# Hybrid block: gated recurrence, indexed top-k attention, gated merge, final norm

A Trainium2 kernel in Tile, and a series of changes to it. Each change is traced through the code, then its result is given.

The kernel runs a block over 512 tokens and 2048 features: projections, a gated recurrence over eight heads handled in pairs by `hgrn_gen`, attention whose mask comes from an index score and `top_gen`, a gated merge, and an output projection with a residual and a norm. Matrix products run on the tensor engine, those of the recurrence in float32 and most others in float32r with operands that `split` has cut into a high and a low half, and some are formed as seven block products by `pair_unit`. Most weights pass through a two-slot `wr` ring, and intermediate results go to DRAM scratch and are read back. Side work is written as Python generators queued in `lanes`, so every `yield` fixes where its instructions fall in the order of the code, and stores are put off through `late` and `flush`. Tile supplies the semaphores and the slots, so a slot passes on only when every access to its earlier tile is done.

## The inputs

The reference program's inputs, by name, type and shape:

~~~text
x: float32 [1, 512, 2048]
norm_w: float32 [1, 2048]
w_in: float32 [1, 2048, 10128]
lb_table: float32 [2, 1024]
gnorm_a: float32 [1, 128]
q_norm_w: float32 [1, 512]
kv_norm_w: float32 [1, 256]
w_uq: float32 [1, 512, 1024]
w_qidx: float32 [1, 512, 2048]
w_ukv: float32 [1, 256, 2048]
kidx_norm_w: float32 [1, 128]
kidx_norm_b: float32 [1, 128]
w_pa: float32 [1, 1024, 2048]
w_pb: float32 [1, 1024, 2048]
w_out: float32 [1, 2048, 2048]
rel_bias: float32 [32, 8]
final_norm_w: float32 [2048]
~~~

## The kernel

This version passes the check below. Parts that the changes do not touch are left out, as marked.

~~~python
import math
from collections import deque
from contextlib import ExitStack
from types import SimpleNamespace
import numpy as np
import concourse.bass as bass
import concourse.tile as tile
from concourse import mybir
from concourse._compat import with_exitstack
import concourse._compat as _compat
def _quiet(msg, *args, **kwargs):
    kwargs.pop("level", None)
_compat.warn_once_per_call_stack = _quiet
_compat.log.warn_once_per_call_stack = _quiet
try:
    bass.log.warn_once_per_call_stack = _quiet
except Exception:
    pass
F32 = mybir.dt.float32
FR = mybir.dt.float32r
AF = mybir.ActivationFunctionType
OP = mybir.AluOpType
PSUM = bass.MemoryType.PSUM
DRAM = bass.MemoryType.DRAM
U8 = mybir.dt.uint8
T, D = 512, 2048
NK = D // 128
H, HD = 8, 128
EPS = 1e-6
NEG = -1e30
GONE = -3e38
WCAP = 1024
STILL, MOVED, RANK = 16, 48, 16
EVEN = 2
MO = (0, 128, 384, 768)
@with_exitstack
def hybrid_block(ctx, tc, x, w_in, w_uq, w_qidx, w_ukv, w_pa, w_pb, w_out, rel_bias, final_norm_w,
                 x_t, w_first, w_norm, w_cols, c_ident, c_levels, c_buckets, c_flip, out):
    nc = tc.nc
    V, A, G, PE, SP = nc.vector, nc.scalar, nc.gpsimd, nc.tensor, nc.sync
# ... lines 41 to 43 left out
    const = ctx.enter_context(tc.tile_pool(name="const", bufs=1))
    wpool = ctx.enter_context(tc.tile_pool(name="weights", bufs=3))
    xpool = ctx.enter_context(tc.tile_pool(name="xt", bufs=1))
    mmp = ctx.enter_context(tc.tile_pool(name="mmp", bufs=4, space=PSUM))
    sdp = ctx.enter_context(tc.tile_pool(name="sdp", bufs=4, space=PSUM))
    dram = ctx.enter_context(tc.tile_pool(name="scratch", bufs=1, space=DRAM))
    ctx.enter_context(tc.manual_schedule())
    def bank(name):
        return sdp.tile([128, 512], F32, name=name, tag="sd")
    def split(hi, lo, src):
        A.activation(hi, src, AF.Copy)
        V.tensor_tensor(lo, src, hi.bitcast(F32), op=OP.subtract)
    def mm3(ps, lh, ll, rh, rl, first, last):
        PE.matmul(ps, lh, rh, start=first, stop=False, skip_group_check=True)
        PE.matmul(ps, lh, rl, start=False, stop=False, skip_group_check=True)
        PE.matmul(ps, ll, rh, start=False, stop=last, skip_group_check=True)
    def mm(ps, l, r, first, last):
        PE.matmul(ps, l, r, start=first, stop=last, skip_group_check=True)
    ones_r = const.tile([128, 128], FR, name="ones_r")
    ones = ones_r.bitcast(F32)
    cols = const.tile([128, 32], F32, name="cols")
    eps = cols[:, 31:32]
    G.memset(eps, EPS)
    lb = const.tile([128, H], F32, name="lb")
    oml = const.tile([128, H], F32, name="oml")
    widx = const.tile([128, 4, 16], F32, name="widx")
    wc = const.tile([128, 16], F32, name="wc")
    c_qw, c_kvw, c_iw, c_ib, c_gw = cols[:, 16:20], cols[:, 20:22], cols[:, 22:23], cols[:, 23:24], cols[:, 24:25]
    ya_d = dram.tile([2, H, 128, T], F32, name="ya_d")
    yb_d = dram.tile([2, H, 128, T], F32, name="yb_d")
    t5_d = dram.tile([2, H, 384], F32, name="t5_d")
    gate_d = dram.tile([48, 128, T], F32, name="gate_d")
    bh_d = dram.tile([H, 128, 256], F32, name="bh_d")
    m21_d = dram.tile([2, 128, 8, 256], F32, name="m21_d")
    ckv_d = dram.tile([2, 128, T], F32, name="ckv_d")
    cq_d = dram.tile([4, 128, T], F32, name="cq_d")
    v_d = dram.tile([128, 4, 256], F32, name="v_d")
    qf_d = dram.tile([2, 4, 128, T], F32, name="qf_d")
    pools = {}
    def enter(name, side=None, space=None):
        cm = tc.tile_pool(name=name, bufs=1, side=side, reuse_waits="tile")
        pools[name] = (cm, cm.__enter__())
        return pools[name][1]
    def leave(name):
        pools.pop(name)[0].__exit__(None, None, None)
    R = SimpleNamespace(load=0.0)
# ... lines 90 to 92 left out
    def load(i):
        parts, kc, n = specs[i][:3]
        t = wpool.tile([128, WCAP], F32, name="wr", bufs=2)
        v = t[:, :kc * n].rearrange("p (k n) -> p k n", k=kc)
        for lo, hi, src in parts:
            SP.dma_start(v[:, :, lo:hi], src.rearrange("(k p) n -> p k n", p=128))
        raws[i] = t
    def load_ahead():
        while issued[0] < min(issued[1] + 2, len(specs)):
            load(issued[0])
            issued[0] += 1
    def weight_places(at):
        return [wpool.tile([128, WCAP + 64], FR, name=name)[:, at:at + WCAP] for name in ("wh", "wl")]
    def pair_sums(t, at):
        b = t.rearrange("p (q n) -> p q n", q=4)
        sv = R.g.tile([128, 4, 256], F32, name="sv", bufs=R.sv)
# ... lines 109 to 112 left out
        bh = R.g.tile([128, 3, 256], FR, name="bh", bufs=3)
        bl = R.g.tile([128, 3, 256], FR, name="bl", bufs=3)
# ... lines 115 to 120 left out
    def prep(i, ahead=3):
        while issued[1] < min(i + ahead, len(specs)):
# ... lines 123 to 134 left out
            if len(specs[j]) > 3 and isinstance(specs[j][3], str):
                both = R.s2.tile([128, 2, WCAP], FR, name="wk", tag=specs[j][3])
# ... lines 137 to 144 left out
    def flush():
        for f in late[0]:
            f()
        late[0], late[1] = late[1], []
# ... lines 149 to 158 left out
    def drain(name):
        lane = lanes[name]
        while lane:
            for _ in lane[0]:
                pass
            lane.popleft()
    jobs, hg = [], {}
    def feat_job(src, col, ntile, nk, kc, rhs, evac, before=None, width=T, after=None, place=0,
# ... lines 167 to 171 left out
        def run():
            if before:
                before()
            ps = [mmp.tile([128, T], F32, name="acc")[:, 0:width] for _ in range(ntile)]
# ... lines 176 to 193 left out
    def x_places(name):
        two = xpool.tile([128, 8, T], FR, name=f"{name}2")
        return [xpool.tile([128, 4, T], FR, name=f"{name}{k}") for k in range(2)] + [two[:, 0:4, :], two[:, 4:8, :]]
    xh, xl = x_places("xh"), x_places("xl")
    def x_rhs(k):
        return xh[k // 4][:, k % 4, :], xl[k // 4][:, k % 4, :]
    xs_h, xs_l = [], []
    def start():
# ... lines 202 to 205 left out
        for k in range(8):
            if k in (EVEN, EVEN + 1):
                R.x.tile([128, STILL if k == EVEN else 64 - STILL], F32, name=f"gap{k}")
            R.xt.append(R.x.tile([128, 2, T], F32, name=f"xt{k}", tag=f"sh{k}"))
            if k < 6:
                xs_l.append(R.x.tile([128, 4, 256], FR, name=f"sl{k}", tag=f"sl{k}"))
            else:
                R.dg = R.x.tile([128, 1024], F32, name=f"dg{k}", tag=f"sl{k}")
# ... lines 214 to 219 left out
        sums = p0.tile([128, 2, T], F32, name="sums")
        def load_x(k, i=None):
            n = slice(0, 2) if i is None else slice(i, i + 1)
            SP.dma_start(R.xt[k][:, n, :], x_t[:, 2 * k + n.start:2 * k + n.stop, :])
        def load_w(c):
            k0, k1 = parts[c]
            wr.append(p0.tile([128, 4, 272], F32, name="fr", bufs=3))
            SP.dma_start(wr[c][:, 0:k1 - k0, :], w_first[:, k0:k1, :])
# ... lines 228 to 235 left out
        def load_group(c):
            load_x(2 * c - 2)
            load_w(c)
            load_x(2 * c - 1)
        load_group(2)
        heat_src = p0.tile([128, 128], F32, name="rows")
# ... lines 242 to 244 left out
        warm = mmp.tile([128, T], F32, name="acc")
# ... lines 246 to 248 left out
        accs = [pool.tile([128, T], F32, name="pf", tag=tag)[:, 0:272] for pool, tag in pools4]
        squares = {}
        def square(k):
            squares[k] = p0.tile([128, 2, T], F32, name="sq", bufs=3)
            A.activation(squares[k], R.xt[k], AF.Square)
        def add(k):
            if k:
                V.tensor_tensor(sums, squares.pop(0) if k == 1 else sums, squares.pop(k), op=OP.add)
# ... lines 257 to 264 left out
        for c, (k0, k1) in enumerate(parts):
            n = slice(0, k1 - k0)
            wh.append(p0.tile([128, 4, 272], FR, name="fh", bufs=3))
            wl.append(p0.tile([128, 4, 272], FR, name="fl", bufs=3))
# ... lines 269 to 295 left out
    def stats():
# ... lines 297 to 304 left out
        v = hg[0, "v"] = R.v0.tile([128, 4, 256], F32, name="hv")
# ... lines 306 to 308 left out
    def spread():
        ps = bank("st")
        PE.matmul(ps, ones, R.dg[:, 128:640], start=True, stop=True)
        A.activation(R.row, ps, AF.Copy)
    def normal(k):
        for i in range(2):
            y = R.xt[k][:, i, :]
            V.scalar_tensor_tensor(y, y, wc[:, 2 * k + i:2 * k + i + 1], R.row, op0=OP.mult, op1=OP.mult)
    def renew(k, low):
        s = slice(2 * (k % 2), 2 * (k % 2) + 2)
        hi, lo = (a[k // 2][:, s, :] for a in (xh, xl))
        if low:
            V.tensor_tensor(lo, R.xt[k], hi.bitcast(F32), op=OP.subtract)
        else:
            A.activation(hi, R.xt[k], AF.Copy)
    def open_branches():
# ... lines 325 to 327 left out
        R.M = R.s.tile([128, 1280], F32, name="M")
        R.ckh = R.s.tile([128, 2, T], FR, name="ckh")
        R.ckl = R.s.tile([128, 2, T], FR, name="ckl")
        R.ident = R.s.tile([128, 128], F32, name="ident")
        R.levels = R.s.tile([128, 6, 32], U8, name="levels")
        SP.dma_start(R.ident, c_ident)
        lev = R.q.tile([128, 6, 32], F32, name="lev", tag="bf")
# ... lines 335 to 337 left out
        R.ckv = R.i.tile([128, 2, T], F32, name="ckv")
# ... lines 339 to 341 left out
    def t5_gen():
        rb = R.i.tile([128, H], F32, name="rb")
        rbs = [R.i.tile([128, H], FR, name=f"rb{i}") for i in "hl"]
        oh = R.i.tile([128, 384], FR, name="oh")
        tl = R.i.tile([H, 384], F32, name="tl")
        ts = [R.i.tile([H, 384], FR, name=f"tl{i}", tag=f"sum{i}") for i in "hl"]
        flip = R.i.tile([128, 128], FR, name="flip")
        far = R.i.tile([H, 1], F32, name="far")
        G.memset(rb, 0.0)
        SP.dma_start(rb[0:32], rel_bias)
        raw = R.i.tile([128, 512], F32, name="nt", bufs=2)
# ... lines 353 to 355 left out
        yield
        A.activation(oh, raw[:, 0:384], AF.Copy)
        A.activation(flip, raw[:, 384:], AF.Copy)
        split(*rbs, rb)
        yield
        ps = bank("t5")
        for i, r in enumerate(rbs):
            mm(ps[:H, :384], r, oh, i == 0, i == 1)
        V.tensor_copy(far, ps[:H, 0:1])
        V.tensor_scalar(tl, ps[:H, :384], far, None, op0=OP.subtract)
        split(*ts, tl)
        for i in range(2):
            late[1].append(lambda i=i: SP.dma_start(t5_d[i], ts[i].bitcast(F32)))
        for _ in range(3):
            yield
        for h in range(0, H, 2):
            bf = R.i.tile([128, 2, 2, 256], FR, name="bf")
# ... lines 373 to 377 left out
            ps = bank("t5")
            for i in range(2):
                mm(ps, flip, bf[:, i].rearrange("p h c -> p (h c)"), i == 0, i == 1)
            e = R.i.tile([128, 2, 256], F32, name="nt", bufs=2)
            V.tensor_copy(e, ps.rearrange("p (h c) -> p h c", h=2))
            late[1].append(lambda h=h, e=e: SP.dma_start(bh_d[h:h + 2].rearrange("h p c -> p h c"), e))
            yield
    def lb_gen():
        mx = R.i.tile([128, H], F32, name="mx")
        V.tensor_tensor(mx, cols[:, 0:8], cols[:, 8:16], op=OP.max)
        V.tensor_sub(lb, cols[:, 0:8], mx)
        V.tensor_sub(oml, cols[:, 8:16], mx)
        A.activation(lb, lb, AF.Exp)
        A.activation(oml, oml, AF.Exp)
        V.tensor_add(oml, lb, oml)
        V.reciprocal(oml, oml)
        V.tensor_tensor(lb, lb, oml, op=OP.mult)
        V.tensor_scalar(oml, lb, -1.0, 1.0, op0=OP.mult, op1=OP.add)
        yield
    def cq_evac(j0):
        def evac(c, ps):
            t = R.cq[:, j0 + c, :]
            A.activation(t, ps, AF.Copy)
            late[1].append(lambda: SP.dma_start(cq_d[j0 + c], t))
        return evac
    def kx_evac(c, ps):
        V.tensor_tensor(R.kx[:, 0, :], ps, R.row, op=OP.mult)
    def ckv_evac(c, ps):
        t = R.g.tile([128, 2, 256], F32, name=f"c{c}").rearrange("p a b -> p (a b)")
        A.activation(t, ps, AF.Copy)
        late[1].append(lambda: SP.dma_start(ckv_d[c], t))
    def rstd_row(ps, width, r=None):
        r = R.i.tile([128, T], F32, name="rr") if r is None else r
        A.activation(r, ps, AF.Ln, bias=eps, scale=1.0 / width)
        A.activation(r, r, AF.Exp, scale=-0.5)
        return r
    def q_sums(j0):
        for j in (j0, j0 + 1):
            s = R.i.tile([128, T], F32, name="nsq", bufs=2)
            A.activation(s, R.cq[:, j, :], AF.Square)
            if j == 0:
                R.qs = R.i.tile([128, T], F32, name="qs")
# ... lines 420 to 427 left out
        sh = R.i.tile([128, T], FR, name="sumh")
        sl = R.i.tile([128, T], FR, name="suml")
# ... lines 430 to 433 left out
        ps = bank("ns")
        mm(ps, ones_r, sh, True, False)
        mm(ps, ones_r, sl, False, True)
        rstd_row(ps, 512, R.rq)
        yield
    def q_rows():
        for j0 in (0, 2):
            for _ in range(3):
                yield
            ts = [R.g.tile([128, 2, 256], F32, name=f"c{i}").rearrange("p a b -> p (a b)") for i in range(2)]
            for i, t in enumerate(ts):
                SP.dma_start(t, cq_d[j0 + i])
            yield
            for i, t in enumerate(ts):
                V.scalar_tensor_tensor(t, t, c_qw[:, j0 + i:j0 + i + 1], R.rq, op0=OP.mult, op1=OP.mult)
                A.activation(R.cqh[:, j0 + i, :], t, AF.Copy)
                yield
                V.tensor_tensor(R.cql[:, j0 + i, :], t, R.cqh[:, j0 + i, :].bitcast(F32), op=OP.subtract)
            yield
            yield
    def norm_gen(raw, n, w, hi, lo):
        ss = []
        for j in range(n):
            ss.append(R.i.tile([128, T], F32, name="nsq", bufs=2))
            A.activation(ss[j], raw[:, j, :], AF.Square)
            if j:
                V.tensor_add(ss[j], ss[j - 1], ss[j])
        yield
        sh = R.i.tile([128, T], FR, name="sumh")
        sl = R.i.tile([128, T], FR, name="suml")
        split(sh, sl, ss[-1])
        yield
        yield
        ps = bank("ns")
        mm(ps, ones_r, sh, True, False)
        mm(ps, ones_r, sl, False, True)
        r = rstd_row(ps, n * 128)
        yield
        ts = [R.i.tile([128, T], F32, name="nt", bufs=2) for _ in range(n)]
        for j in range(n):
            V.scalar_tensor_tensor(ts[j], raw[:, j, :], w[:, j:j + 1], r, op0=OP.mult, op1=OP.mult)
        yield
        for j in range(n):
            split(hi[:, j, :], lo[:, j, :], ts[j])
        yield
    def kidx_gen():
        def spread(src):
            sh = R.i.tile([128, T], FR, name="sumh")
            sl = R.i.tile([128, T], FR, name="suml")
            split(sh, sl, src)
            yield
            yield
            ps = bank("ns")
            mm(ps, ones_r, sh, True, False)
            mm(ps, ones_r, sl, False, True)
            return ps
        ps = yield from spread(R.kx[:, 0, :])
        t = R.i.tile([128, T], F32, name="nt", bufs=2)
        V.scalar_tensor_tensor(t, ps, -1.0 / 128, R.kx[:, 0, :], op0=OP.mult, op1=OP.add)
        s = R.i.tile([128, T], F32, name="nsq", bufs=2)
        A.activation(s, t, AF.Square)
        yield
        ps = yield from spread(s)
        r = rstd_row(ps, 128)
        yield
        V.scalar_tensor_tensor(t, t, c_iw, r, op0=OP.mult, op1=OP.mult)
        V.tensor_scalar(t, t, c_ib, None, op0=OP.add)
        split(R.kih, R.kil, t)
        yield
    IDX_SCALE = 16 ** -0.5 * 128 ** -0.5
    waiting = []
    def qidx_evac(h0):
        def evac(c, ps):
            qh = R.q.tile([128, 384], FR, name="qih", bufs=3)
            ql = R.q.tile([128, 384], FR, name="qil", bufs=3)
            split(qh, ql, ps)
            if len(waiting) > 1:
                lanes["misc"].append(waiting.pop(0))
            waiting.append(idx_gen(h0 + c, qh, ql))
        return evac
    def idx_gen(h, qh, ql):
# ... lines 515 to 519 left out
        r = R.q.tile([128, 1280], F32, name="relu", bufs=2)
        for b in (3, 2, 1):
            m = slice(MO[b], MO[b] + b * 128 + 128)
            A.activation(r[:, m], place[b], AF.Relu, scale=IDX_SCALE)
        for b in (3, 2, 1):
            m = slice(MO[b], MO[b] + b * 128 + 128)
            w = widx[:, b, h:h + 1]
            if h == 0:
                V.tensor_scalar(R.M[:, m], r[:, m], w, None, op0=OP.mult)
            else:
                V.scalar_tensor_tensor(R.M[:, m], r[:, m], w, R.M[:, m], op0=OP.mult, op1=OP.add)
        yield
    def top_gen():
        credit = 0.0
        V.memset(R.M[:, 0:128], 0.0)
        for b in range(4):
            V.memset(R.M[0:64, MO[b] + b * 128 + 64:MO[b] + b * 128 + 128], NEG)
        for b in (1, 2, 3):
            m = R.M[:, MO[b]:MO[b] + b * 128 + 128]
            for i in range(16):
                while credit <= 0:
                    yield
                    credit += 2.7 - R.load
                credit -= 0.4 + 0.27 * (b + 1)
                m8 = R.s.tile([128, 8], F32, name="m8", bufs=2)
                V.max(m8, m)
                V.match_replace(m, m8, m, GONE)
                if i == 15:
                    V.tensor_scalar(m, m, -2e38, NEG, op0=OP.is_gt, op1=OP.mult)
    def place(p, shape, dtype, name, tag):
        if p == 1 or tag not in ("hf", "hq"):
            return R.h.tile(shape, dtype, name=name, tag=tag)
        return R.i.tile(shape, dtype, name=name, tag=f"{tag}{p or 3}")
    def load_v(p):
        v = hg[p, "v"] = R.v.tile([128, 4, 256], F32, name="hv", bufs=2)
        SP.dma_start(v, v_d)
    def ai_job(p, raw=False):
        at = len(specs)
        c0 = 2048 + p * 256
        for k in range(0, NK, 4):
            specs.append(([(0, 256, w_in[k * 128:(k + 4) * 128, c0:c0 + 256])], 4, 256, MOVED))
        def run():
            steps = {5: stats, 7: spread, 9: lambda: normal(0), 11: lambda: (normal(1), normal(2)),
                     13: lambda: normal(3), 15: lambda: (normal(4), normal(5))}
            ps = [mmp.tile([128, T], F32, name="acc") for _ in range(2)]
# ... lines 565 to 578 left out
            if raw:
                v = R.i.tile([128, 4, 256], F32, name="sv", bufs=2)
# ... lines 581 to 585 left out
            v = hg[p, "v"] = R.v.tile([128, 4, 256], F32, name="hv", bufs=2)
# ... lines 587 to 589 left out
    def renew_pair(k, then):
        renew(k, False)
        for j in then:
            normal(j)
        renew(k, True)
    def af_evac(p):
        def evac(c, ps):
            if c == 0:
                hg[p, "f"] = place(p, [128, 2, T], F32, "hf", "hf")
            A.activation(hg[p, "f"][:, c, :], ps, AF.Sigmoid)
            forget(p, c)
        return evac
    def forget(p, c):
        f, h = hg[p, "f"][:, c, :], 2 * p + c
        A.activation(f, f, AF.Identity, bias=lb[:, h:h + 1], scale=oml[:, h:h + 1])
    def early_load(p):
        for i, n in enumerate("qf"):
            hg[p, n] = place(p, [128, 2, T], F32, "h" + n, "h" + n)
            SP.dma_start(hg[p, n], qf_d[i, 2 * p - 4:2 * p - 2].rearrange("f p t -> p f t"))
    def early_gen():
        for p in (3, 2):
# ... lines 611 to 615 left out
            if p == 3:
                early_load(2)
    def aq_evac(p):
        def evac(c, ps):
            if c == 0:
                hg[p, "q"] = place(p, [128, 2, T], F32, "hq", "hq")
            A.activation(hg[p, "q"][:, c, :], ps, AF.Silu)
            if c == 1:
                lanes["hgrn"].append(hgrn_gen(p))
        return evac
    def hgrn_gen(p):
        f, q = (hg[p, n] for n in "fq")
        gate = R.h.tile([128, 2, T], F32, name="hg")
        SP.dma_start(gate, gate_d[2 * p:2 * p + 2].rearrange("f p t -> p f t"))
        S = R.h.tile([128, 8, 128], F32, name="hS")
        near = R.h.tile([128, 8, 32], F32, name="hnear")
        G.memset(near, 0.0)
        qk = R.h.tile([128, 2, 2, T], F32, name="hqk")
        R.load = 1.3
        A.activation(qk[:, 1], f, AF.Copy, bias=1.0, scale=-1.0)
        V.tensor_tensor(qk[:, 0], q, f, op=OP.mult)
        q0, tot = (a.rearrange("p c t -> p (c t)") for a in (q, f))
        q, k = qk[:, 0], qk[:, 1]
        qf, kf = (a.rearrange("p c t -> p (c t)") for a in (q, k))
        yield
        for _ in range({2: 1, 0: 1, 1: 1}.get(p, 0)):
            yield
        def scores(l, ps):
            m = max(32, 1 << l >> 1)
            for n in range(8):
                for h in range(0, 128, m if l < 6 else 2 * m):
                    s = n * 128 + h
                    t = s if l < 6 else s + m
                    mm(ps[h:h + m, n * m:n * m + m], kf[:, s:s + m], (qf if l else q0)[:, t:t + m], True, True)
        def decay(l):
            m = 1 << (l - 1)
            nb = 1024 // (2 * m)
            x = bass.AP(tensor=qf.tensor, offset=qf.offset + m, ap=[qf.ap[0], [1024 - m, 2], [2 * m, nb], [1, m]])
            tv = tot.rearrange("p (n a) -> p a n", a=2)
            V.tensor_tensor(x, x, tv[:, :, :, None].to_broadcast([128, 2, nb, m]), op=OP.mult)
            nt = R.h.tile([128, nb], F32, name=f"tot{l}", tag=f"tot{l % 2}")
            V.tensor_tensor(nt, tv[:, 0, :], tv[:, 1, :], op=OP.mult)
            return nt
        def take(l, ps):
            V.copy_predicated(near, R.levels[:, l:l + 1, :].to_broadcast([128, 8, 32]),
                              ps[:, 0:256].rearrange("p (n t) -> p n t", n=8))
        for l in range(1, 8):
            R.load = (0, 2.9, 2.2, 2.0, 1.9, 1.8, 1.5, 1.4)[l]
            if l == 4:
                G.memset(S, 0.0)
# ... lines 666 to 675 left out
            else:
                m = 1 << (l - 1)
                for h in range(0, 128, 2 * m):
                    A.activation(S[h:h + m, :, h + m:h + 2 * m],
                                 ps[h:h + m, 0:8 * m].rearrange("p (n t) -> p n t", n=8), AF.Copy)
            if l == 6:
                for h in range(0, 128, 32):
                    A.activation(S[h:h + 32, :, h:h + 32], near[h:h + 32], AF.Copy)
            yield
        R.load = 0.0
        if p == 1:
            yield
        kd = R.h.tile([128, 2, 3, 128], F32, name="hkd")
        for c in range(2):
            pt = bank("hkt")
            for j in range(3):
                PE.transpose(pt[:, j * 128:(j + 1) * 128], k[:, c, j * 128:(j + 1) * 128], R.ident)
            A.activation(kd[:, c], pt[:, :384].rearrange("p (j t) -> p j t", j=3), AF.Copy)
        yield
        while (p, "v") not in hg:
            yield
        R.load = 1.4
        v = hg[p, "v"]
        st = R.h.tile([128, 2, 3, 128], F32, name="hst")
        for c in range(2):
            pp = bank("hp")
            for j in range(3):
                mm(pp[:, j * 128:(j + 1) * 128], kd[:, c, j, :], v[:, j, c * 128:(c + 1) * 128],
                   j == 0, True)
            A.activation(st[:, c, 0, :], pp[:, 0:128], AF.Copy)
            for j in (1, 2):
                V.scalar_tensor_tensor(st[:, c, j, :], st[:, c, j - 1, :],
                                       tot[:, c * 4 + j:c * 4 + j + 1],
                                       pp[:, j * 128:(j + 1) * 128], op0=OP.mult, op1=OP.add)
        yield
        sq = k
        zs = []
        o = place(p, [128, 2, T], F32, "ho", "hf")
        for c in range(2):
            po = bank("ho")
            for j in range(4):
                sl = slice(j * 128, (j + 1) * 128)
                mm(po[:, sl], v[:, j, c * 128:(c + 1) * 128], S[:, 4 * c + j, :], j == 0, j == 0)
                if j:
                    mm(po[:, sl], st[:, c, j - 1, :], q[:, c, sl], False, True)
            A.activation(o[:, c], po, AF.Copy, scale=128 ** -0.5)
            A.activation(sq[:, c], po, AF.Square, scale=128 ** -0.5)
        R.load = 0.0
        yield
        for c in range(2):
            zs.append((place(p, [128, T], FR, "hzh", ("hkd", "hst")[c]),
                       place(p, [128, T], FR, "hzl", ("hq", "hS")[c])))
            split(*zs[c], sq[:, c])
        R.load = 1.4
        yield
        R.load = 0.0
        for c in range(2):
            ps = bank("hz")
            mm(ps, ones_r, zs[c][0], True, False)
            mm(ps, ones_r, zs[c][1], False, True)
            A.activation(sq[:, c], ps, AF.Ln, bias=eps, scale=1.0 / 128)
        A.activation(sq, sq, AF.Exp, scale=-0.5)
        yield
        R.load = 1.4
        for c in range(2):
            V.scalar_tensor_tensor(o[:, c], o[:, c], c_gw, gate[:, c], op0=OP.mult, op1=OP.mult)
        yield
        R.load = 1.2
        V.tensor_tensor(sq, sq, o, op=OP.mult)
        yield
        R.load = 1.3
        for c in range(2):
            y = [place(p, [128, T], FR, f"hy{i}", (("hkd", "hst"), ("hq", "hS"))[i][c]) for i in range(2)]
            split(*y, sq[:, c])
            for i in range(2):
                late[1].append(lambda y=y[i], i=i, h=2 * p + c: SP.dma_start(ya_d[i, h], y.bitcast(F32)))
        yield
    at_ = {}
    def uq_evac(p):
        def evac(c, ps):
            if c == 0:
                at_[p, "q"] = [R.a.tile([128, 2, T], FR, name=f"aq{i}") for i in range(2)]
            hi, lo = (a[:, c, :] for a in at_[p, "q"])
            A.activation(hi, ps, AF.Copy, scale=128 ** -0.5)
            V.scalar_tensor_tensor(lo, ps, 128 ** -0.5, hi.bitcast(F32), op0=OP.mult, op1=OP.subtract)
        return evac
    def ukv_job(p):
        at = len(specs)
        specs.append(([(0, 512, w_ukv[0:256, p * 512:(p + 1) * 512])], 2, 512))
        def run():
            drain("att")
            prep(at)
            wh, wl = halves.pop(at)
            kt = at_[p, "k"] = [R.a.tile([128, 2, T], FR, name=f"ak{i}") for i in range(2)]
            v = at_[p, "v"] = [R.a.tile([128, 4, 256], FR, name=f"av{i}") for i in range(2)]
            for c in range(2):
                ps = mmp.tile([128, T], F32, name="acc")
# ... lines 773 to 777 left out
            for t2 in range(2):
                ps = mmp.tile([128, T], F32, name="acc")
# ... lines 780 to 790 left out
    def att_bias(h):
        bh = R.a.tile([128, 256], F32, name="bh")
        SP.dma_start(bh, bh_d[h])
        at_[h, "g"] = R.a.tile([128, T], F32, name="ag", bufs=2)
        SP.dma_start(at_[h, "g"], gate_d[8 + h])
        MB = R.a.tile([128, 4, 256], F32, name="MB")
        G.tensor_tensor(MB[:, 0, 128:], R.M[:, 0:128], bh[:, 128:], op=OP.add)
        for b in (1, 2, 3):
            e = MO[b] + (b + 1) * 128
            G.tensor_tensor(MB[:, b, :], R.M[:, e - 256:e], bh, op=OP.add)
        return MB
    def att_scores(p, c, MB):
        (qh, ql), (kh, kl) = at_[p, "q"], at_[p, "k"]
        bA, bB, bC = bank("lA"), bank("lB"), bank("lC")
        place = {3: bA, 2: bB[:, 0:384], 0: bB[:, 384:512], 1: bC[:, 0:256]}
        for b in (3, 2, 0, 1):
            s, n = slice(b * 128, (b + 1) * 128), slice(0, (b + 1) * 128)
            mm3(place[b], qh[:, c, s], ql[:, c, s], kh[:, c, n], kl[:, c, n], True, True)
        P = R.a.tile([128, 1280], F32, name="P")
        mx = R.a.tile([128, 6], F32, name="mx", bufs=2)
        sm = R.a.tile([128, 4], F32, name="sm", bufs=2)
        def add_max(o, i0, i1, init, acc):
            V.tensor_tensor_reduce(o, i0, i1, scale=1.0, scalar=init, op0=OP.add, op1=OP.max,
                                   accum_out=acc)
        for b in (3, 2, 0, 1):
            n, o = (b + 1) * 128, MO[b]
            init = GONE
            if b >= 2:
                init = mx[:, 2 + b:3 + b]
                add_max(P[:, o:o + n - 256], place[b][:, 0:n - 256], R.M[:, o:o + n - 256], GONE, init)
            w = min(n, 256)
            add_max(P[:, o + n - w:o + n], place[b][:, n - w:n], MB[:, b, 256 - w:], init, mx[:, b:b + 1])
        V.tensor_scalar(mx[:, 0:4], mx[:, 0:4], -1.0, None, op0=OP.mult)
        blocks = [P[:, MO[b]:MO[b] + (b + 1) * 128] for b in range(4)]
        yield
        yield
        for b in (3, 2, 0, 1):
            A.activation(blocks[b], blocks[b], AF.Exp, bias=mx[:, b:b + 1], accum_out=sm[:, b:b + 1])
        if p == 0:
            yield
        V.reciprocal(sm, sm)
        for b in (3, 2, 0, 1):
            V.tensor_scalar(blocks[b], blocks[b], sm[:, b:b + 1], None, op0=OP.mult)
        return blocks
    PT_AT = (0, 512, 1024, 896)
    def att_turn(blocks):
        bk = [bank("tA"), bank("tB"), bank("tC")]
        hi = R.a.tile([128, 1280], FR, name="PT")
        for kt in range(4):
            for b in range(kt, 4):
                o = PT_AT[kt] + (b - kt) * 128
                PE.transpose(bk[o // 512][:, o % 512:o % 512 + 128],
                             blocks[b][:, kt * 128:kt * 128 + 128], R.ident)
        lo = R.a.tile([128, 1280], FR, name="P")
        for i, o in enumerate((0, 512, 1024)):
            s = slice(o, min(o + 512, 1280))
            split(hi[:, s], lo[:, s], bk[i][:, 0:s.stop - o])
        return hi, lo
    def att_values(p, c, PT):
        vh, vl = at_[p, "v"]
        po = bank("po")
        for kt in range(4):
            n = (4 - kt) * 128
            f, s = slice(c * 128, (c + 1) * 128), slice(PT_AT[kt], PT_AT[kt] + n)
            mm3(po[:, kt * 128:], vh[:, kt, f], vl[:, kt, f], PT[0][:, s], PT[1][:, s], kt == 0, kt == 3)
        h = 2 * p + c
        y = at_.pop((h, "g"))
        V.tensor_tensor(y, po, y, op=OP.mult)
        if p < 3:
            hl = [R.a.tile([128, T], FR, name=f"ay{i}") for i in range(2)]
            split(*hl, y)
            for i in range(2):
                late[1].append(lambda i=i: SP.dma_start(yb_d[i, h], hl[i].bitcast(F32)))
        else:
            split(*(R.yb[i][1][:, h - 4, :] for i in range(2)), y)
    def att_gen(p):
        def rest(n):
            for _ in range(n + (p > 0)):
                yield
        while lanes["top"]:
            yield
        MB = att_bias(2 * p)
        yield
        yield
        P = yield from att_scores(p, 0, MB)
        MB = att_bias(2 * p + 1)
        yield from rest(3)
        PT = att_turn(P)
        yield from rest(2)
        att_values(p, 0, PT)
        P = yield from att_scores(p, 1, MB)
        yield from rest(3)
        PT = att_turn(P)
# ... lines 884 to 886 left out
    def open_norms():
        R.c = enter("ranks", side="right")
        R.cqh = R.c.tile([128, 4, T], FR, name="cqh")
        R.cql = R.c.tile([128, 4, T], FR, name="cql")
        R.r = enter("raws", side="right")
        R.kih = R.r.tile([128, T], FR, name="kih")
        R.kil = R.r.tile([128, T], FR, name="kil")
        R.rq = R.r.tile([128, T], F32, name="rq")
        R.i = enter("norms", side="right")
        R.cq = R.i.tile([128, 4, T], F32, name="cq")
        R.kx = R.i.tile([128, 1, T], F32, name="kx")
    def open_pairs():
# ... lines 899 to 904 left out
        R.g.tile([128, STILL], F32, name="gap")
        R.sv, R.at = 2, STILL
    def pair_gen():
        yield
        yield
        for k in range(8):
            a11, a21, a12, a22 = (R.xt[k][:, i, j:j + 256] for i in (0, 1) for j in (0, 256))
            d = R.i.tile([128, 4, 256], F32, name="sv", bufs=2)
# ... lines 913 to 917 left out
            xs_h.append(R.x.tile([128, 4, 256], FR, name=f"sh{k}", tag=f"sh{k}"))
            if k >= 6:
                xs_l.append(R.x.tile([128, 4, 256], FR, name=f"sl{k}", tag=f"sl{k}"))
# ... lines 921 to 929 left out
    PRODUCTS = ((0, 0), (2, 1), (5, 4), (4, 5), (3, 3), (1, 6), (6, 2))
    def pair_specs(src, cols, n, even=-1):
        for k in range(n):
            parts = [(i * 256, i * 256 + 256, src[k * 256:(k + 1) * 256, c:c + 256]) for i, c in enumerate(cols)]
            if cols[1] == cols[0] + 256:
                parts = [(0, 512, src[k * 256:(k + 1) * 256, cols[0]:cols[0] + 512])]
            specs.append((parts, 2, 512, "pair", k == even))
    def pair_unit(at, n, rhs, evac, tokens_out=False, ahead={}):
        pools7 = [(mmp, "acc"), (sdp, "sd")] * 3 + [(mmp, "acc")]
        ps = [pool.tile([128, 2, 256], F32, name="pp", tag=tag) for pool, tag in pools7]
# ... lines 940 to 954 left out
    def pair_job(src, cols, n, rhs, evac):
        at = len(specs)
        pair_specs(src, cols, n)
        jobs.append(lambda: pair_unit(at, n, rhs, evac))
    def pair_evac(dst, fn):
        def evac(ps):
            p1, p2, p6, p7, p5, p3, p4 = ps
            c11, c12, c21, c22 = (R.g.tile([128, 2, 256], F32, name=f"c{i}") for i in range(4))
            A.activation(c11, p1, AF.Copy)
            V.tensor_tensor(c12, p6, c11, op=OP.add)
            V.tensor_tensor(c11, p2, c11, op=OP.add)
            V.tensor_tensor(c21, p7, c12, op=OP.add)
            V.tensor_tensor(c12, p5, c12, op=OP.subtract)
            V.tensor_tensor(c22, p5, c21, op=OP.subtract)
            V.tensor_tensor(c12, p3, c12, op=OP.add)
            V.tensor_tensor(c21, p4, c21, op=OP.add)
            for c, f, t in ((c12, 0, 0), (c22, 0, 256), (c11, 1, 0), (c21, 1, 256)):
                def store(c=c, f=f, t=t):
                    A.activation(c, c, fn[f])
                    late[1].append(lambda: SP.dma_start(dst[f][:, :, t:t + 256].rearrange("f p t -> p f t"), c))
                late[1].append(store)
        return evac
    def gate_pair(j):
        fn = AF.Silu if j < 16 else AF.Sigmoid
        pair_job(w_in, [GATE_COL[j], GATE_COL[j] + 256], NK // 2, x_pair,
                 pair_evac([gate_d[j:j + 2], gate_d[j + 2:j + 4]], [fn, fn]))
    GATE_COL = [3072 + j * 128 for j in range(8)] + [5008 + j * 128 for j in range(8)]
    GATE_COL += [6032 + j * 128 for j in range(32)]
    def gate_job(j0, after):
        def evac(c, ps):
            g = R.u.tile([128, T], F32, name="gs", bufs=4)
            A.activation(g, ps, AF.Sigmoid)
            late[1].append(lambda: SP.dma_start(gate_d[j0 + c], g))
        feat_job(w_in, GATE_COL[j0], 4, NK, 2, x_rhs, evac, after=after)
    jobs.append(lambda: enter("top", side="right").tile([128, 8], F32, name="gap"))
# ... lines 990 to 1012 left out
    def close_pairs():
        for _ in range(3):
            flush()
        leave("pairs")
        leave("sums")
# ... lines 1018 to 1022 left out
    def end_index():
        lanes["misc"].extend(waiting)
        drain("misc")
        leave("idx")
        leave("raws")
        R.h = enter("hgrn", side="right")
        lanes["hgrn"].extend((hgrn_gen(3), hgrn_gen(2)))
        lanes["norm"].append(norm_gen(R.ckv, 2, c_kvw, R.ckh, R.ckl))
        lanes["t5"].append(t5_gen())
    def open_att():
        drain("norm")
        drain("t5")
        while len(lanes["hgrn"]) > 1:
            for _ in lanes["hgrn"].popleft():
                pass
        flush()
        flush()
        leave("norms")
        R.a = enter("att")
    def af_aq(p):
        feat_job(w_in, 1024 + p * 256, 2, NK, 4, x_rhs, af_evac(p))
        feat_job(w_in, p * 256, 2, NK, 4, x_rhs, aq_evac(p))
    def uqkv(p):
        feat_job(w_uq, p * 256, 2, 4, 4, c_rhs, uq_evac(p), place=RANK)
        ukv_job(p)
    jobs.append(end_index)
# ... lines 1049 to 1056 left out
    def load_y(y, src, h0, h1):
        for h in range(h0, h1, 2):
            for i in range(2):
                SP.dma_start(y[i][h // 4][:, h % 4:h % 4 + 2, :].bitcast(F32),
                             src[i, h:h + 2].rearrange("h p t -> p h t"))
    R.ya, R.yb = ([[], []] for _ in range(2))
    def take_x(y, g):
        for i, a in enumerate(("xh", "xl")):
            n = 4 if g < 2 else 8
            t = xpool.tile([128, n, T], FR, name=f"y{a[1]}", tag=f"{a}{g}")
            y[i].extend(t[:, j:j + 4, :] for j in range(0, n, 4))
# ... lines 1068 to 1077 left out
    def y_rhs(name):
        return lambda k: tuple(y[k // 4][:, k % 4, :] for y in getattr(R, name))
# ... lines 1080 to 1082 left out
    def load_gates(i, j0):
        for j in range(i + j0, i + j0 + 2):
            mg[j] = R.u.tile([128, T], F32, name="mg", bufs=6)
            SP.dma_start(mg[j], gate_d[j])
    def pa_evac(j0):
        def evac(c, ps):
            g = mg.pop(16 + j0 + c)
            V.tensor_tensor(g, ps, g, op=OP.mult)
            late[1].append(lambda: SP.dma_start(gate_d[16 + j0 + c], g))
        return evac
# ... lines 1093 to 1109 left out
    def merge_pair(k, u0, u1):
        mh, ml = (R.m.tile([128, 3, 256], FR, name=f"m{i}{k}") for i in "hl")
        last = [R.u.tile([128, 256], FR, name=f"m21{i}") for i in "hl"]
        pool, tag = (xpool, ("xh0", "xh1", "xl0", "xl1")[k]) if k < 4 else (R.s2, f"so{k}")
        sums = pool.tile([128, 2, 4, 256], FR, name=f"so{k}", tag=tag)
        a11, a21, a12, a22 = (u[:, j:j + 256] for u in (u0, u1) for j in (0, 256))
        two = u1.rearrange("p (a t) -> p a t", a=2)
        d = R.v0.tile([128, 4, 256], F32, name="hv")
# ... lines 1118 to 1137 left out
    def pb_evac(j0):
        us = []
        def evac(c, ps):
            j = j0 + c
            g, u = mg.pop(32 + j), mg.pop(16 + j)
            V.tensor_tensor(g, ps, g, op=OP.mult)
            V.tensor_tensor(u, u, g, op=OP.add)
            us.append(u)
            if c:
                lanes["misc"].append(merge_pair(j0 // 2, *us))
        return evac
# ... lines 1149 to 1162 left out
    def out_job():
# ... lines 1164 to 1169 left out
        def run():
            two = [xpool.tile([128, 2, D], F32, name=f"o{t}", tag=tag) for t, tag in enumerate(("xh2", "xl2"))]
            os = [two[t // 2][:, t % 2, :] for t in range(4)]
            def block_evac(c0):
                def evac(ps):
                    p1, p2, p6, p7, p5, p3, p4 = ps
                    c = R.v0.tile([128, 4, 256], F32, name="hv")
                    one, u2 = c[:, 0:2, :], c[:, 2:4, :]
                    u3 = R.g.tile([128, 544], F32, name="u3")[:, :512].rearrange("p (f n) -> p f n", f=2)
                    def part(t0, f0, in0, in1, op):
                        V.tensor_tensor(two[t0 // 2][:, :, c0 + f0:c0 + f0 + 256], in0, in1, op=op)
                    A.activation(one, p1, AF.Copy)
                    V.tensor_tensor(u2, p6, one, op=OP.add)
                    part(0, 256, p2, one, OP.add)
                    V.tensor_tensor(u3, p7, u2, op=OP.add)
                    V.tensor_tensor(u2, p5, u2, op=OP.subtract)
                    part(2, 0, p5, u3, OP.subtract)
                    part(0, 0, p3, u2, OP.add)
                    part(2, 256, p4, u3, OP.add)
                return evac
            a21, xr, fw = [], [], []
            def load_a21():
                for i in range(2):
                    a21.append(xpool.tile([128, 8, 256], FR, name=f"a21{i}", tag=f"xh{i}"))
                for k in (0, 4):
                    for i in range(2):
                        SP.dma_start(a21[i][:, k:k + 4, :].bitcast(F32), m21_d[i, :, k:k + 4, :])
            def load_rest(t, pool, **kw):
                xr.append(pool.tile([128, D], F32, **kw)[:, 0:1536])
                SP.dma_start(xr[t], x2[t * 128:(t + 1) * 128, 0:1536])
            def load_ends():
                load_rest(0, xpool, name="xr0", tag="xl1")
                fw.append(xpool.tile([128, D], F32, name="fw", tag="xl0"))
                SP.dma_start(fw[0], final_norm_w[None, :].to_broadcast([128, D]))
# ... lines 1204 to 1213 left out
            ss = R.o.tile([128, 4, 3], F32, name="ss")
            r = R.o.tile([128, 4], F32, name="rfin")
# ... lines 1216 to 1224 left out
            def rest(t):
                o = os[t][:, 0:1536]
                V.tensor_tensor(o, o, xr[t], op=OP.add)
                junk = R.o.tile([128, 1536], mybir.dt.bfloat16, name="junk")
                A.activation(junk, o, AF.Square, accum_out=ss[:, t, 0:1])
            ps = [pool.tile([128, T], F32, name="acc", tag=tag)
# ... lines 1231 to 1251 left out
            def weigh(t):
                V.tensor_tensor(os[t][:, 0:1536], os[t][:, 0:1536], fw[:, 0:1536], op=OP.mult)
            def residual(t, i):
# ... lines 1255 to 1257 left out
                junk = R.o.tile([128, 256], F32, name="junk2", bufs=2)
# ... lines 1259 to 1327 left out
_INS = ['x', 'w_in', 'w_uq', 'w_qidx', 'w_ukv', 'w_pa', 'w_pb', 'w_out', 'rel_bias', 'final_norm_w']
_OUTS = [((1, 512, 2048), 'float32')]
def kernel(**inputs):
# ... lines 1331 to 1335 left out
    def rows(*names):
        return np.concatenate([np.asarray(inputs[n], np.float32).reshape(-1, 128) for n in names])
    def by_partition(a):
        return a.reshape(NK, 128, -1).transpose(1, 0, 2)
# ... lines 1340 to 1345 left out
    for name, a in given:
        a = np.ascontiguousarray(a)
        arrays[f"in_{name}_dram"] = a
        args.append(nc.dram_tensor(f"in_{name}_dram", a.shape, mybir.dt.from_np(a.dtype),
                                   kind="ExternalInput").ap())
    for i, (shape, dtype) in enumerate(_OUTS):
        dt = mybir.dt.from_np(np.dtype(dtype))
        args.append(nc.dram_tensor(f"out_{i}_dram", shape, dt, kind="ExternalOutput").ap())
# ... lines 1354 to 1358 left out
~~~

## The check

Each version is built for the chip and then run in the instruction-level simulator with its race detector on. The run must end, and the outputs must be finite and agree with the reference within bounds. A version can fail by a data race (a PSUM bank conflict among them), a semaphore race, a deadlock, NaN or inf, wrong values, a read of memory that it has not written, or a refusal by the build. The simulator fills memory that was never written with NaN and refuses most reads of bytes that still belong to an earlier tile. Tile gives a tile its slot at its first write; tiles of one tag take their slots in the order in which the code first writes them, while other ready work may be reordered; a deadlock over slots is found when the kernel is built.

## Change 1, to the kernel above

This one passes the check and is taken as given; a later change starts from it.

~~~diff
--- before.py
+++ after.py
@@ -738,14 +738,16 @@
         yield
         R.load = 1.4
         for c in range(2):
-            V.scalar_tensor_tensor(o[:, c], o[:, c], c_gw, gate[:, c], op0=OP.mult, op1=OP.mult)
+            V.scalar_tensor_tensor(q[:, c], o[:, c], c_gw, gate[:, c], op0=OP.mult, op1=OP.mult)
+        hg[p, "out"] = True
         yield
         R.load = 1.2
-        V.tensor_tensor(sq, sq, o, op=OP.mult)
+        V.tensor_tensor(sq, sq, q, op=OP.mult)
         yield
         R.load = 1.3
+        both = place(p, [128, 2, T], FR, "hyl", "hS")
         for c in range(2):
-            y = [place(p, [128, T], FR, f"hy{i}", (("hkd", "hst"), ("hq", "hS"))[i][c]) for i in range(2)]
+            y = [place(p, [128, T], FR, "hyh", ("hkd", "hst")[c]), both[:, c, :]]
             split(*y, sq[:, c])
             for i in range(2):
                 late[1].append(lambda y=y[i], i=i, h=2 * p + c: SP.dma_start(ya_d[i, h], y.bitcast(F32)))
@@ -869,7 +871,7 @@
                 yield
         while lanes["top"]:
             yield
-        MB = att_bias(2 * p)
+        MB = at_.pop("MB") if p else att_bias(0)
         yield
         yield
         P = yield from att_scores(p, 0, MB)
@@ -879,6 +881,8 @@
         yield from rest(2)
         att_values(p, 0, PT)
         P = yield from att_scores(p, 1, MB)
+        if p < 3:
+            at_["MB"] = att_bias(2 * p + 2)
         yield from rest(3)
         PT = att_turn(P)
         yield from rest(2)
@@ -1032,9 +1036,8 @@
     def open_att():
         drain("norm")
         drain("t5")
-        while len(lanes["hgrn"]) > 1:
-            for _ in lanes["hgrn"].popleft():
-                pass
+        while (0, "out") not in hg:
+            next(lanes["hgrn"][0])
         flush()
         flush()
         leave("norms")
~~~

## Change 2, to the kernel above

This one passes the check and is taken as given; a later change starts from it.

~~~diff
--- before.py
+++ after.py
@@ -641,12 +641,21 @@
         for _ in range({2: 1, 0: 1, 1: 1}.get(p, 0)):
             yield
         def scores(l, ps):
-            m = max(32, 1 << l >> 1)
+            m = 1 << l >> 1
+            w = max(32, m)
             for n in range(8):
-                for h in range(0, 128, m if l < 6 else 2 * m):
+                for h in range(0, 128, w if l < 6 else 2 * w):
                     s = n * 128 + h
-                    t = s if l < 6 else s + m
-                    mm(ps[h:h + m, n * m:n * m + m], kf[:, s:s + m], (qf if l else q0)[:, t:t + m], True, True)
+                    if l == 0:
+                        o, r = ps[h:h + 32, n * 32:n * 32 + 32], q0[:, s:s + 32]
+                    elif l < 6:
+                        o = ps[h:h + 32, n * 16:n * 16 + 16]
+                        r = qf[:, s:s + 32].rearrange("p (b a t) -> p a b t", a=2, t=m)[:, 1]
+                    else:
+                        g = h + m * (n % 2)
+                        o = ps[g:g + m, n // 2 * m:n // 2 * m + m]
+                        r = qf[:, s + m:s + 2 * m]
+                    mm(o, kf[:, s:s + w], r, True, True)
         def decay(l):
             m = 1 << (l - 1)
             nb = 1024 // (2 * m)
@@ -657,8 +666,16 @@
             V.tensor_tensor(nt, tv[:, 0, :], tv[:, 1, :], op=OP.mult)
             return nt
         def take(l, ps):
-            V.copy_predicated(near, R.levels[:, l:l + 1, :].to_broadcast([128, 8, 32]),
-                              ps[:, 0:256].rearrange("p (n t) -> p n t", n=8))
+            if l == 0:
+                V.copy_predicated(near, R.levels[:, 0:1, :].to_broadcast([128, 8, 32]),
+                                  ps[:, 0:256].rearrange("p (n t) -> p n t", n=8))
+                return
+            m = 1 << (l - 1)
+            b = 16 // m
+            mask = R.levels[:, l:l + 1, :].rearrange("p n (b a t) -> p n a b t", a=2, t=m)[:, :, 1]
+            V.copy_predicated(near.rearrange("p n (b a t) -> p n a b t", a=2, t=m)[:, :, 1],
+                              mask.to_broadcast([128, 8, b, m]),
+                              ps[:, 0:128].rearrange("p (n b t) -> p n b t", n=8, t=m))
         for l in range(1, 8):
             R.load = (0, 2.9, 2.2, 2.0, 1.9, 1.8, 1.5, 1.4)[l]
             if l == 4:
@@ -676,8 +693,10 @@
             else:
                 m = 1 << (l - 1)
                 for h in range(0, 128, 2 * m):
-                    A.activation(S[h:h + m, :, h + m:h + 2 * m],
-                                 ps[h:h + m, 0:8 * m].rearrange("p (n t) -> p n t", n=8), AF.Copy)
+                    for e in range(2):
+                        g = h + m * e
+                        A.activation(S[h:h + m, e::2, h + m:h + 2 * m],
+                                     ps[g:g + m, 0:4 * m].rearrange("p (n t) -> p n t", n=4), AF.Copy)
             if l == 6:
                 for h in range(0, 128, 32):
                     A.activation(S[h:h + 32, :, h:h + 32], near[h:h + 32], AF.Copy)
@@ -733,8 +752,7 @@
             ps = bank("hz")
             mm(ps, ones_r, zs[c][0], True, False)
             mm(ps, ones_r, zs[c][1], False, True)
-            A.activation(sq[:, c], ps, AF.Ln, bias=eps, scale=1.0 / 128)
-        A.activation(sq, sq, AF.Exp, scale=-0.5)
+            A.activation(sq[:, c], ps, AF.Abs_reciprocal_sqrt, bias=eps, scale=1.0 / 128)
         yield
         R.load = 1.4
         for c in range(2):
@@ -879,6 +897,8 @@
         yield from rest(2)
         att_values(p, 0, PT)
         P = yield from att_scores(p, 1, MB)
+        if p < 3:
+            at_["MB"] = att_bias(2 * p + 2)
         yield from rest(3)
         PT = att_turn(P)
         yield from rest(2)
~~~

## Change 3, to the kernel above

~~~diff
--- before.py
+++ after.py
@@ -738,14 +738,16 @@
         yield
         R.load = 1.4
         for c in range(2):
-            V.scalar_tensor_tensor(o[:, c], o[:, c], c_gw, gate[:, c], op0=OP.mult, op1=OP.mult)
+            V.scalar_tensor_tensor(q[:, c], o[:, c], c_gw, gate[:, c], op0=OP.mult, op1=OP.mult)
+        hg[p, "out"] = True
         yield
         R.load = 1.2
-        V.tensor_tensor(sq, sq, o, op=OP.mult)
+        V.tensor_tensor(sq, sq, q, op=OP.mult)
         yield
         R.load = 1.3
+        both = place(p, [128, 2, T], FR, "hyl", "hS")
         for c in range(2):
-            y = [place(p, [128, T], FR, f"hy{i}", (("hkd", "hst"), ("hq", "hS"))[i][c]) for i in range(2)]
+            y = [place(p, [128, T], FR, "hyh", ("hkd", "hst")[c]), both[:, c, :]]
             split(*y, sq[:, c])
             for i in range(2):
                 late[1].append(lambda y=y[i], i=i, h=2 * p + c: SP.dma_start(ya_d[i, h], y.bitcast(F32)))
~~~

The change writes the gated output of `hgrn_gen` into `q` instead of `o`, sets `hg[p, "out"]`, and keeps both low halves in one `hS` tile. Two things are to be checked: whether all matmul reads of `q` precede the gated write, and whether `hzl`, `both` and the next pair's `S` follow each other in `hS` with all reads and late stores of each emitted before the next write.

`q` is `qk[:, 0]`. Its last matmul reads are `mm(po[:, sl], st[:, c, j - 1, :], q[:, c, sl], False, True)`, emitted for both `c` three yields before the gated write. After that write only `V.tensor_tensor(sq, sq, q, op=OP.mult)` reads `q`, and `sq` is `qk[:, 1]`, a separate half. The product is still `o * c_gw * gate * sq`, and nothing after it reads `o`.

In `hS`, `S` is last read by the `po` matmuls, then `hzl` for `c` = 1 is written and read by `mm(ps, ones_r, zs[c][1], False, True)`, three yields before `both` is first written. `both` takes 2 * 512 * 4 = 4096 bytes per partition, the same as `S`. Its two stores are appended to `late[1]` in one resume, so one `flush` emits both. The low half for `c` = 1 was already stored from `hS` through that list, so the slot's last access keeps its place, ahead of the next pair's `G.memset(S, 0.0)` at `l == 4`. No yield moves, and the lanes keep their order.

Verdict: it passes the check.

Result: the version passed the check.

## Change 4, on top of change 1

~~~diff
--- before.py
+++ after.py
@@ -871,7 +871,7 @@
                 yield
         while lanes["top"]:
             yield
-        MB = at_.pop("MB") if p else att_bias(0)
+        MB = att_bias(2 * p)
         yield
         yield
         P = yield from att_scores(p, 0, MB)
@@ -881,8 +881,6 @@
         yield from rest(2)
         att_values(p, 0, PT)
         P = yield from att_scores(p, 1, MB)
-        if p < 3:
-            at_["MB"] = att_bias(2 * p + 2)
         yield from rest(3)
         PT = att_turn(P)
         yield from rest(2)
~~~

The change removes the `att_bias` prefetch for the next pair, so that each `att_gen` again builds its own first `MB`. Two things are to be checked: whether all reads of the previous `MB` and `bh` are emitted before `att_bias(2 * p)` writes those slots, and whether each `at_[h, "g"]` is loaded before `att_values` pops it, with at most two `ag` tiles live.

`att_scores` issues every `add_max` that reads `MB` before its first `yield`. `MB = att_bias(2 * p + 1)` stands after `P = yield from att_scores(p, 0, MB)` has returned, so the single `MB` slot has all its reads emitted by then. `att_bias(2 * p)` of the next pair comes in a later generator: `ukv_job` calls `drain("att")`, which exhausts the earlier `att_gen` before it makes `at_[p, "k"]`. `bh` is read only by the four `G.tensor_tensor` adds inside the same `att_bias` call, so a later load waits only for work already emitted.

`att_bias(h)` stores `at_[h, "g"]` and starts its load before it returns. Heads `2 * p` and `2 * p + 1` are both set before `att_values(p, 0, PT)` pops the first, which makes two `ag` tiles for `bufs=2`. That call multiplies `y` and splits it, the last reads of the tile. With the early call gone, the next `ag` load is in the next pair's `att_bias`, which takes this finished slot. No `yield` is added or removed, and every slot wait points back to emitted work.

Verdict: it passes the check.

Result: the version passed the check.

## Change 5, on top of change 2

~~~diff
--- before.py
+++ after.py
@@ -738,7 +738,7 @@
                 if j:
                     mm(po[:, sl], st[:, c, j - 1, :], q[:, c, sl], False, True)
             A.activation(o[:, c], po, AF.Copy, scale=128 ** -0.5)
-            A.activation(sq[:, c], po, AF.Square, scale=128 ** -0.5)
+            A.activation(sq[:, c], po, AF.Square, scale=1.0 / 128)
         R.load = 0.0
         yield
         for c in range(2):
@@ -887,7 +887,7 @@
                 yield
         while lanes["top"]:
             yield
-        MB = att_bias(2 * p)
+        MB = at_.pop("MB") if p else att_bias(0)
         yield
         yield
         P = yield from att_scores(p, 0, MB)
~~~

The change sets the scale of the `Square` activation in `hgrn_gen` to `1.0 / 128` and makes every `att_gen` after the first pop the prefetched `MB`. Two things are to be checked: whether the sums of `sq` reach `Abs_reciprocal_sqrt` on the scale that its own factor, `eps` and `o` require, and whether the popped `MB` and its `ag` tile belong to head `2 * p` and are still live.

`o` is `po` times `128 ** -0.5`, so the norm needs the mean of `po² / 128` over the 128 features. `ones_r` sums `sq` over the partitions, and `Abs_reciprocal_sqrt` applies its own `scale=1.0 / 128` and adds `eps`. An activation scales its input before the function, so `Square` with `scale=1.0 / 128` yields `po² / 16384`, 128 times less than `po² / 128`. The mean that reaches the root is 128 times too small while `eps` stays 1e-6. Where the mean is large against `eps`, the factor comes out `128 ** 0.5`, about 11.3 times too large.

`o` keeps its old scale, so `sq * o` carries that factor into `ya_d`. `pb_evac` adds the two branches in `V.tensor_tensor(u, u, g, op=OP.add)`, and a factor on one of them cannot cancel later.

The other place is in order: `att_gen(p - 1)` stores `att_bias(2 * p)`, and no `att_bias` call comes between that and the pop, so `MB` and `at_[2 * p, "g"]` are live and match. The output is wrong through the recurrence branch alone.

Verdict: it gives wrong values.

Result: the version gave wrong values.

~~~text
output 0 (1, 512, 2048): relative error 6.816e-01 (under 2e-2 is asked for); farthest at (0, 498, 852): -4.446757793426514 for 5.947637557983398
~~~
